# A change to a kernel

A Trainium2 kernel in Tile. Each change is traced through the code before it is run; then its result is given, and at the end why.

## The inputs

From the reference program:

~~~python
D_MODEL = 1024
BATCH = 1
SEQ = 256
DEPTH = 1
GRID_W = 64
CTX_LEN = 256
N_HEADS_M = 4
HEAD_DIM_M = 128
W_M = N_HEADS_M * HEAD_DIM_M
N_HEADS_H = 4
HEAD_DIM_H = 128
W_H = N_HEADS_H * HEAD_DIM_H
CONV_K = 3
CHUNK_M = 64
CHUNK_H = 32
N_EXPERTS = 32
TOP_K = 4
D_EXPERT = D_MODEL
SWIGLU_LIMIT = 7.0
SWIGLU_ALPHA = 1.702
MOE_BLOCK = 256
EPS = 1e-6
SPLIT_SIZES = (2 * W_M, W_M, W_M, W_H, W_H, W_H, 2 * W_H, D_MODEL, D_MODEL, 4 * N_HEADS_M)
SPLIT_POINTS = tuple(np.cumsum(SPLIT_SIZES)[:-1].tolist())
N_IN = int(sum(SPLIT_SIZES))
kernel_name = 'hybrid_mlstm_hgrn2_moe_dit'
_drawn_inputs = setup_inputs
def setup_inputs(seed: int = 0) -> dict:
    key = jax.random.key(seed)
    ks = jax.random.split(key, 32)
    nrm = jax.random.normal
    D, F, E, H = D_MODEL, D_EXPERT, N_EXPERTS, N_HEADS_M
    i_bias = 0.1 * nrm(ks[10], (DEPTH, 2, H))
    f_bias = 3.0 + 3.0 * jax.random.uniform(ks[11], (DEPTH, 2, H))
    b_in = jnp.concatenate([0.02 * nrm(ks[12], (DEPTH, N_IN - 4 * H)),
                            jnp.concatenate([i_bias, f_bias], axis=1).reshape(DEPTH, 4 * H)], axis=-1)
    return {
        'x': nrm(ks[0], (BATCH, SEQ, D)),
        'c': nrm(ks[1], (BATCH, D)),
        'ctx': nrm(ks[2], (BATCH, CTX_LEN, D)),
        'c_ctx': nrm(ks[3], (D,)),
        'w_ada': 0.5 * D ** -0.5 * nrm(ks[4], (DEPTH, D, 6 * D)),
        'b_ada': 0.02 * nrm(ks[5], (DEPTH, 6 * D)),
        'norm_mix_pre': 1.0 + 0.05 * nrm(ks[6], (DEPTH, D)),
        'norm_mix_post': 1.0 + 0.05 * nrm(ks[7], (DEPTH, D)),
        'norm_ffn_pre': 1.0 + 0.05 * nrm(ks[8], (DEPTH, D)),
        'norm_ffn_post': 1.0 + 0.05 * nrm(ks[9], (DEPTH, D)),
        'w_in': D ** -0.5 * nrm(ks[13], (DEPTH, D, N_IN)),
        'b_in': b_in,
        'conv_w': (CONV_K * CONV_K) ** -0.5 * nrm(ks[14], (DEPTH, CONV_K, CONV_K, 2 * W_M)),
        'lb_raw': 0.1 * nrm(ks[15], (DEPTH + 1, 2, W_H)),
        'm_norm': 1.0 + 0.05 * nrm(ks[16], (DEPTH, W_M)),
        'h_norm': 1.0 + 0.05 * nrm(ks[17], (DEPTH, W_H)),
        'w_pa': W_M ** -0.5 * nrm(ks[18], (DEPTH, W_M, D)),
        'w_pb': W_H ** -0.5 * nrm(ks[19], (DEPTH, W_H, D)),
        'w_out': D ** -0.5 * nrm(ks[20], (DEPTH, D, D)),
        'w_router': D ** -0.5 * nrm(ks[21], (DEPTH, D, E)),
        'b_router': 0.01 * nrm(ks[22], (DEPTH, E)),
        'w_gu': D ** -0.5 * nrm(ks[23], (DEPTH, E, D, 2 * F)),
        'b_gu': 0.02 * nrm(ks[24], (DEPTH, E, 2 * F)),
        'w_dn': F ** -0.5 * nrm(ks[25], (DEPTH, E, F, D)),
        'b_dn': 0.02 * nrm(ks[26], (DEPTH, E, D)),
    }
def setup_inputs(seed=0):
    import zlib
    import numpy as np
    out = dict(_drawn_inputs(seed))
    spreads = {}
    factors = {'norm_ffn_post': 3.786, 'lb_raw': 8.0, 'b_router': 4.083, 'b_gu': 8.0, 'b_dn': 8.0}
    for name, (base, spread) in spreads.items():
        noise = np.random.default_rng([zlib.crc32(name.encode()), seed]).standard_normal(out[name].shape)
        drawn = base * np.exp(spread * noise) if base else spread * noise
        out[name] = __import__('jax').numpy.asarray(drawn.astype(out[name].dtype))
    for name, factor in factors.items():
        out[name] = (out[name] * factor).astype(out[name].dtype)
    return out
~~~

## The kernel

This version passes the check below. Parts that the changes do not touch are left out, as marked.

~~~python
from contextlib import ExitStack
import concourse.bass as bass
import concourse.tile as tile
from concourse import mybir
from concourse._compat import with_exitstack
F32 = mybir.dt.float32
F32R = mybir.dt.float32r
BF = mybir.dt.bfloat16
I32 = mybir.dt.int32
U32 = mybir.dt.uint32
AF = mybir.ActivationFunctionType
OP = mybir.AluOpType
AX = mybir.AxisListType
PSUM = bass.MemoryType.PSUM
P = 128
D = 1024
KB = 8
T = 256
NTOK = 512
HM = 4
E = 32
CAP = 64
EPS = 1e-6
BIG = 30000.0
NEG = -1e30
LEVELS = (64, 32, 16, 8, 4, 2, 1)
NTERM = 11
MQ, MK, MV, MO = 0, 512, 1024, 1536
HQ, HI, HG, HF = 2048, 2560, 3072, 3584
GA, GB, MG = 4608, 5632, 6656
C_ID, C_TRI, C_IOT, C_ROW, C_CM = 0, 128, 256, 320, 352
C_LM = C_CM + 256
NCONST = C_LM + NTERM * 32
def _constants():
    import numpy as np
    c = np.zeros((P, NCONST), np.float32)
    p = np.arange(P)
    c[:, C_ID:C_ID + P] = np.eye(P)
    c[:, C_CM:C_CM + P] = np.where(p[:, None] <= p[None, :], 0.0, NEG)
    c[:, C_CM + P:C_CM + 2 * P] = np.where(p[:, None] >= p[None, :], 0.0, NEG)
    s = (p % 32)[:, None]
    t = np.arange(32)[None, :]
    term = 0
    for b in LEVELS[2:]:
        same = s // (2 * b) == t // (2 * b)
        c[:, C_LM + 32 * term:][:, :32] = same & (s % (2 * b) < b) & (t % (2 * b) >= b)
        c[:, C_LM + 32 * (term + 1):][:, :32] = same & (s % (2 * b) >= b) & (t % (2 * b) < b)
        term += 2
    c[:, C_LM + 32 * term:][:, :32] = s == t
    c[:, C_TRI:C_TRI + P] = p[:, None] < p[None, :]
    c[:, C_IOT:C_IOT + 64] = np.arange(64)[None, :]
    c[:, C_ROW:C_ROW + 32] = np.arange(32)[None, :]
    return c
@with_exitstack
def layer_kernel(ctx: ExitStack, tc, x, c, ctxt, c_ctx, w_ada, b_ada, n_mix_pre, n_mix_post, n_ffn_pre,
                 n_ffn_post, w_in, b_in, conv_w, lb_raw, m_norm, h_norm, w_pa, w_pb, w_out, w_router,
                 b_router, w_gu, b_gu, w_dn, b_dn, consts, out, dbg=None):
    nc = tc.nc
    x, ctxt, out = x[0], ctxt[0], out[0]
    w_ada, b_ada, w_in, b_in, conv_w = w_ada[0], b_ada[0], w_in[0], b_in[0], conv_w[0]
    w_pa, w_pb, w_out, w_router, b_router = w_pa[0], w_pb[0], w_out[0], w_router[0], b_router[0]
    w_gu, b_gu, w_dn, b_dn = w_gu[0], b_gu[0], w_dn[0], b_dn[0]
    def show(name, ap):
        if dbg is not None and name in dbg:
            nc.gpsimd.dma_start(dbg[name], ap)
    def pool(name, space=None, stack=ctx):
        kw = {} if space is None else {"space": space}
        return stack.enter_context(tc.tile_pool(name=name, bufs=1, reuse_waits="tile", **kw))
    def bcast_rows(vec, n):
        return bass.AP(tensor=vec.tensor, offset=vec.offset, ap=[[0, P], [1, n]])
    cp = pool("cp")
    keep = pool("keep")
    ident = cp.tile([P, P], F32, name="ident")
    tri = cp.tile([P, P], BF, name="tri")
    onb = cp.tile([P, P], BF, name="onb")
    idb = cp.tile([P, P], BF, name="idb")
    iot = cp.tile([P, CAP], F32, name="iot")
    ecol = cp.tile([P, E], F32, name="ecol")
    wr_sb = cp.tile([P, KB, E], F32, name="wr_sb")
    br_sb = cp.tile([P, E], F32, name="br_sb")
    eps = cp.tile([P, 1], F32, name="eps")
    yss = cp.tile([P, 16], F32, name="yss")
    nwt = cp.tile([P, 32], F32, name="nwt")
    nc.vector.memset(eps, EPS)
    nc.vector.memset(onb, 1.0)
    B_ADA, N_PRE, CV, CCTX, B_IN = 0, 48, 56, 64, 72
    CONV, LB, MN, HN = 0, 72, 88, 92
    g2n = keep.tile([P, D], F32, name="g2n")
    xr = keep.tile([P, 4 * D], F32, name="xr")
    x1, h2 = (xr[:, i * 2 * D:(i + 1) * 2 * D].rearrange("p (c d) -> p c d", c=2) for i in range(2))
    hmh = keep.tile([P, 4 * 512], F32, name="hmh")
    h_m, h_h = (hmh[:, i * D:(i + 1) * D].rearrange("p (c f) -> p c f", c=2) for i in range(2))
    xs = hmh.rearrange("p (k t) -> p k t", k=KB)
    pst = ExitStack()
    psm = pool("psm", PSUM, pst)
    front = ExitStack()
    fp = pool("fp", stack=front)
    qT = fp.tile([P, HM, T], F32, name="qT")
    kT = fp.tile([P, HM, NTOK], F32, name="kT")
    img = [fp.tile([P, 6, 66], F32, name=f"img{i}") for i in range(2)]
    cim = fp.tile([P, 258], F32, name="cim")
    xh = fp.tile([P, KB, NTOK], F32R, name="xh")
    xl = fp.tile([P, KB, NTOK], F32R, name="xl")
    msk = fp.tile([P, NCONST - C_CM], F32, name="msk")
    cmask = msk[:, 0:256].rearrange("p (d t) -> p d t", d=2)
    lmask = msk[:, 256:].rearrange("p (n t) -> p n t", t=32)
    cols = fp.tile([P, 124], F32, name="cols")
    cols2 = fp.tile([P, 96], F32, name="cols2")
    mgb = fp.tile([P, 2], F32, name="mgb")
    wmg = fp.tile([P, KB, 16], F32, name="wmg")
    bvi = fp.tile([P, 2, 512], F32, name="bvi")
    shc = fp.tile([P, 2, KB], F32, name="shc")
    scc = fp.tile([P, 2, KB], F32, name="scc")
    lb = fp.tile([P, 8], F32, name="lb")
    olb = fp.tile([P, 8], F32, name="olb")
    nb = fp.tile([P, 8], F32, name="nb")
    ss = fp.tile([P, 4], F32, name="ss")
    cs = fp.tile([P, KB, 32], F32, name="cs")
    csig = fp.tile([P, 16], F32, name="csig")
    ada_sb = fp.tile([P, 2, 512], F32, name="ada_sb")
    ringr, ringh, ringl = [front.enter_context(tc.tile_pool(name=n, bufs=b, side="right", reuse_waits="tile"))
                           for n, b in (("ringr", 2), ("ringh", 2), ("ringl", 2))]
    def raw_tile():
        return ringr.tile([P, 2048], F32, name="w", tag="w")
    st = ExitStack()
    sp = pool("sp", stack=st)
    rows = sp.tile([P, P], F32, name="rows")
    rows2 = sp.tile([P, P], F32, name="rows2")
    x_sb = x1
    mrow = sp.tile([P, 512], F32, name="mrow")
    ada_w = [sp.tile([P, 2048], F32, name=f"aw{k}") for k in range(KB)]
    nc.scalar.dma_start(ident, consts[:, C_ID:C_ID + P])
    nc.scalar.dma_start(rows[56:64], c[0].rearrange("(a b) -> a b", b=P))
    nc.scalar.dma_start(rows[64:72], c_ctx.rearrange("(a b) -> a b", b=P))
    nc.scalar.dma_start(rows[0:48], b_ada.rearrange("(a b) -> a b", b=P))
    nc.scalar.dma_start(rows[48:56], n_mix_pre[0].rearrange("(a b) -> a b", b=P))
    nc.scalar.dma_start(rows[72:124], b_in[0:6656].rearrange("(a b) -> a b", b=P))
    nc.sync.dma_start(x_sb, x.rearrange("(t p) d -> p t d", p=P))
    for k in range(KB):
        nc.sync.dma_start(ada_w[k], w_ada[k * P:(k + 1) * P, 0:2048])
    nc.scalar.dma_start(rows2[0:72], conv_w.rearrange("i j (a b) -> (i j a) b", b=P))
    nc.scalar.dma_start(rows2[72:88], lb_raw.rearrange("l d (a b) -> (l d a) b", b=P))
    nc.scalar.dma_start(rows2[88:92], m_norm[0].rearrange("(a b) -> a b", b=P))
    nc.scalar.dma_start(rows2[92:96], h_norm[0].rearrange("(a b) -> a b", b=P))
    for t_ in (mgb, ada_sb, cs):
        nc.vector.memset(t_, 0.0)
    for i in range(2):
        nc.gpsimd.memset(img[i], 0.0)
    nc.gpsimd.memset(cim, 0.0)
    def ada_load(c0, k):
        w = raw_tile()
        nc.sync.dma_start(w, w_ada[k * P:(k + 1) * P, c0:c0 + 2048])
        return w
    def ada_mm(bank, w, k):
        for j in range(4):
            nc.tensor.matmul(bank[32 * j:32 * j + 32, :], cs[:, k, :], w[:, 512 * j:512 * j + 512],
                             start=(k == 0), stop=(k == KB - 1), skip_group_check=True)
    def mm_bank():
        return psm.tile([P, 512], F32, name="mm", tag="mm", bufs=3)
    def half(w_, k0, nk, c0, n):
        def load():
            w = raw_tile()
            nc.sync.dma_start(w.rearrange("p (k f) -> p k f", f=n),
                              w_[k0 * P:(k0 + nk) * P, c0:c0 + n].rearrange("(k p) f -> p k f", p=P))
            return w
        return load
    def split(w, eng):
        hi = ringh.tile([P, 2048], F32R, name="wh", tag="wh")
        nc.scalar.copy(hi, w)
        lo = ringl.tile([P, 2048], F32R, name="wl", tag="wl")
        eng.tensor_tensor(lo, w, hi.bitcast(F32), op=OP.subtract)
        return hi, lo
    def mm3(o, l_, r_, start, stop):
        nc.tensor.matmul(o, l_[0], r_[0], start=start, stop=False)
        nc.tensor.matmul(o, l_[0], r_[1], start=False, stop=False)
        nc.tensor.matmul(o, l_[1], r_[0], start=False, stop=stop)
    tcol = psm.tile([P, 124], F32, name="tcol", tag="tr", bufs=1)
    nc.tensor.transpose(tcol, rows[0:124], ident[0:124, 0:124])
    nc.vector.tensor_copy(cols, tcol)
    nc.scalar.activation(csig, cols[:, CV:CV + 16], AF.Sigmoid)
    nc.vector.tensor_mul(cs[:, :, 0:2], cols[:, CV:CV + 16].rearrange("p (r k) -> p k r", k=KB),
                         csig.rearrange("p (r k) -> p k r", k=KB))
    tcol2 = psm.tile([P, 96], F32, name="tcol2", tag="O", bufs=1)
    nc.tensor.transpose(tcol2, rows2[0:96], ident[0:96, 0:96])
    nc.vector.tensor_copy(cols2, tcol2)
    nc.vector.tensor_sub(lb, cols2[:, LB:LB + 8], cols2[:, LB + 8:LB + 16])
    nc.scalar.activation(olb, lb, AF.Sigmoid, scale=-1.0)
    nc.scalar.activation(lb, lb, AF.Sigmoid)
    def rstd_of(dst, src, n):
        w = dst.shape[-1]
        a, t = nwt[:, 0:w], nwt[:, 16:16 + w]
        nc.vector.tensor_scalar(a, src, -0.5 / n, -0.5 * EPS, op0=OP.mult, op1=OP.add)
        nc.scalar.activation(dst, src, AF.Ln, bias=eps, scale=1.0 / n)
        nc.scalar.activation(dst, dst, AF.Exp, scale=-0.5)
        nc.vector.tensor_mul(t, dst, dst)
        nc.vector.tensor_mul(t, t, a)
        nc.vector.scalar_tensor_tensor(dst, t, 1.5, dst, op0=OP.add, op1=OP.mult)
    def tokens_T(toks, r, junk):
        sl = ss[:, 2 * r:2 * r + 2]
        for i in range(2):
            nc.scalar.activation(junk, toks[:, i], AF.Square, accum_out=sl[:, i:i + 1])
        rstd_of(sl, sl, D)
        for i in range(2):
            nc.vector.tensor_scalar(toks[:, i], toks[:, i], sl[:, i:i + 1], None, op0=OP.mult)
            for g in range(2):
                tp = psm.tile([P, 4, P], F32, name="tp", tag="A", bufs=2)
                for k in range(4):
                    nc.tensor.transpose(tp[:, k], toks[:, i, (4 * g + k) * P:(4 * g + k + 1) * P], ident)
                dst = xs[:, 4 * g:4 * g + 4, i * P:(i + 1) * P]
                if g == 0:
                    nc.vector.tensor_copy(dst, tp)
                else:
                    nc.scalar.copy(dst, tp)
    def modulate(r):
        for k in range(KB):
            sl = slice(r * T, (r + 1) * T)
            nc.vector.tensor_scalar(xh[:, k, sl], xs[:, k], scc[:, r, k:k + 1], shc[:, r, k:k + 1], op0=OP.mult,
                                    op1=OP.add)
            nc.scalar.activation(xs[:, k], xs[:, k], AF.Identity, scale=scc[:, r, k:k + 1], bias=shc[:, r, k:k + 1])
            nc.vector.tensor_sub(xl[:, k, sl], xs[:, k], xh[:, k, sl].bitcast(F32))
    tokens_T(x_sb, 0, h2[:, 0])
    bank = mm_bank()
    for k in range(KB):
        ada_mm(bank, ada_w[k], k)
    nc.vector.tensor_copy(mrow, bank)
    mt = psm.tile([P, 4, P], F32, name="mt", tag="tr", bufs=1)
    for s in range(4):
        nc.tensor.transpose(mt[:, s], mrow[:, s * P:(s + 1) * P], ident)
    mv_ = mt.rearrange("p s (j r) -> p j s r", r=32)
    sc4 = lambda a: a.rearrange("p (j s) -> p j s", s=4)
    for r in range(2):
        nc.vector.tensor_add(sc4(scc[:, r]), mv_[:, 2:4, :, r], sc4(cols[:, B_ADA + 8:B_ADA + 16]))
        nc.vector.scalar_tensor_tensor(scc[:, r], scc[:, r], 1.0, cols[:, N_PRE:N_PRE + 8], op0=OP.add, op1=OP.mult)
        nc.vector.tensor_add(sc4(shc[:, r]), mv_[:, 0:2, :, r], sc4(cols[:, B_ADA:B_ADA + 8]))
    modulate(0)
    bi = lambda col: cols[:, B_IN + col // P:B_IN + col // P + 1]
    work = []
    sig = []
    def after(instructions):
        stack = ExitStack()
        for i_ in instructions:
            stack.enter_context(tc.issue_after(i_.ins))
        return stack
    def exp_table(instructions):
        with after(instructions):
            ld = nc.scalar.preload_act_table_set("natural_log_exp_and_others")
        return after([ld])
    def step(n=1):
        for _ in range(n):
            while work:
                try:
                    next(work[0])
                    break
                except StopIteration:
                    work.pop(0)
    def blocks_T(n, *evac):
        def run(hi, lo):
            h3, l3 = (a.rearrange("p (k f) -> p k f", k=KB) for a in (hi, lo))
            for j, ev in enumerate(evac):
                def blk(j=j, ev=ev):
                    b = mm_bank()
                    cs_ = slice(j * P, (j + 1) * P)
                    for k in range(KB):
                        mm3(b[:, 0:n], (h3[:, k, cs_], l3[:, k, cs_]), (xh[:, k, 0:n], xl[:, k, 0:n]), k == 0,
                            k == KB - 1)
                    ev(b)
                yield blk
        return run
    def blocks_N(ev):
        def run(hi, lo):
            h3, l3 = (a.rearrange("p (k f) -> p k f", k=KB) for a in (hi, lo))
            for i in range(2):
                def blk(i=i):
                    b = mm_bank()
                    for c2 in range(2):
                        ts_ = slice((2 * i + c2) * P, (2 * i + c2 + 1) * P)
                        for k in range(KB):
                            mm3(b[:, c2 * 256:(c2 + 1) * 256], (xh[:, k, ts_], xl[:, k, ts_]), (h3[:, k], l3[:, k]),
                                k == 0, k == KB - 1)
                    ev(b, i)
                yield blk
        return run
    hg1 = ExitStack()
    hg2 = ExitStack()
    st.close()
    hp = pool("hp", stack=hg1)
    lf = hp.tile([P, 8, NTOK], F32, name="lf")
    kk = hp.tile([P, 8, NTOK], F32, name="kk")
    hq_ = hg2.enter_context(tc.tile_pool(name="hq_", bufs=1, side="right", reuse_waits="tile"))
    hqT = hq_.tile([P, HM, T], F32, name="hqT")
    hi_sb = hq_.tile([P, 4, 512], F32, name="hi_sb")
    scm = [hq_.tile([P, T], F32, name=f"scm{d}") for d in range(2)]
    cons1 = hq_.tile([P, T], F32, name="cons1")
    nc.gpsimd.memset(cons1, 1.0)
    nc.gpsimd.memset(scm[0], 1.0)
    nc.gpsimd.memset(scm[1], 1.0)
    nc.gpsimd.memset(scm[0][:, P:P + 1], 0.0)
    nc.gpsimd.memset(scm[1][:, P - 1:P], 0.0)
    pts = psm.tile([P, 4, P], F32, name="pts")
    nc.vector.memset(pts, 0.0)
    def ev_hq(j):
        def ev(b):
            sg = hq_.tile([P, T], F32, name="sg", tag="sg", bufs=2)
            sig.append(nc.scalar.activation(sg, b[:, 0:T], AF.Sigmoid, bias=bi(HQ + j * P)))
            nc.vector.scalar_tensor_tensor(hqT[:, j], b[:, 0:T], bi(HQ + j * P), sg, op0=OP.add, op1=OP.mult)
        return ev
    def ev_hf(r):
        def ev(b):
            sig.append(nc.scalar.activation(lf[:, r], b, AF.Sigmoid, bias=bi(HF + r * P)))
            sig.append(nc.scalar.activation(kk[:, r], b, AF.Sigmoid, bias=nb[:, r:r + 1], scale=-1.0))
        return ev
    def ev_hi(cc):
        def ev(b, i):
            nc.vector.tensor_add(hi_sb[:, 2 * i:2 * i + 2, cc * 256:(cc + 1) * 256], b.rearrange("p (c f) -> p c f", c=2),
                                 bvi[:, 1:2, cc * 256:(cc + 1) * 256].to_broadcast([P, 2, 256]))
        return ev
    def log_f(r):
        nc.scalar.activation(lf[:, r], lf[:, r], AF.Ln, scale=olb[:, r:r + 1], bias=lb[:, r:r + 1])
        nc.vector.tensor_scalar(kk[:, r], kk[:, r], olb[:, r:r + 1], None, op0=OP.mult)
    def hgrn_head(h):
        q = hqT[:, h]
        rl = (h, 4 + h)
        A = hq_.tile([P, 2, T], F32, name="A", tag="A_", bufs=1)
        nc.vector.tensor_tensor_scan(A[:, 0], scm[0], lf[:, rl[0], 0:T], 0.0, OP.mult, OP.add)
        nc.vector.tensor_tensor_scan(A[:, 1, ::-1], scm[1][:, ::-1], lf[:, rl[1], 0:T][:, ::-1], 0.0, OP.mult, OP.add)
        G = hq_.tile([P, 2, T], F32, name="G", tag="G_", bufs=1)
        nc.gpsimd.memset(G[:, 0, T - 1:T], 0.0)
        nc.gpsimd.memset(G[:, 1, 0:1], 0.0)
        one = cons1[:, 0:T - 1]
        nc.vector.tensor_tensor_scan(G[:, 0, 0:T - 1][:, ::-1], one, lf[:, rl[0], T + 1:NTOK][:, ::-1], 0.0, OP.mult, OP.add)
        nc.vector.tensor_tensor_scan(G[:, 1, 1:T], one, lf[:, rl[1], T:NTOK - 1], 0.0, OP.mult, OP.add)
        nc.scalar.activation(G, G, AF.Exp)
        for d in range(2):
            nc.gpsimd.tensor_tensor(G[:, d], G[:, d], kk[:, rl[d], T:NTOK], op=OP.mult)
        X = xr[:, 0:14 * T].rearrange("p (d l t) -> p d l t", d=2, t=T)
        Y = hq_.tile([P, 2, 4, P], F32, name="Y", tag="Y", bufs=1)
        q2 = q.rearrange("p (c t) -> p c t", c=2)
        ks = hq_.tile([P, T], F32, name="ks", tag="ks", bufs=1)
        nc.gpsimd.tensor_tensor(ks, kk[:, rl[0], 0:T], kk[:, rl[1], 0:T], op=OP.add)
        yield
        for d in range(2):
            qh, kh = (1, 0) if d == 0 else (0, 1)
            for li, B in enumerate(LEVELS):
                a4 = A[:, d].rearrange("p (n u b) -> p n u b", u=2, b=B)
                x4 = X[:, d, li].rearrange("p (n u b) -> p n u b", u=2, b=B)
                n = T // (2 * B)
                ref = a4[:, :, 0, B - 1:B] if d == 0 else a4[:, :, 1, 0:1]
                ref = ref.to_broadcast([P, n, B])
                nc.vector.tensor_sub(x4[:, :, qh], a4[:, :, qh], ref)
                nc.vector.tensor_sub(x4[:, :, kh], ref, a4[:, :, kh])
            nc.scalar.activation(X[:, d], X[:, d], AF.Exp)
            first, last = (0, 1) if d == 0 else (1, 0)
            kc = kk[:, rl[d], 0:T]
            end = A[:, d, P - 1:P] if d == 0 else A[:, d, P:P + 1]
            nc.scalar.activation(Y[:, d, 0:2], A[:, d].rearrange("p (c t) -> p c t", c=2), AF.Exp)
            nc.scalar.activation(Y[:, d, 2], A[:, d, last * P:(last + 1) * P], AF.Exp, bias=end)
            nc.scalar.activation(Y[:, d, 3], A[:, d, first * P:(first + 1) * P], AF.Exp, scale=-1.0, bias=end)
            nc.gpsimd.tensor_tensor(Y[:, d, 0:2], Y[:, d, 0:2], q2, op=OP.mult)
            nc.gpsimd.tensor_tensor(Y[:, d, 2], Y[:, d, 2], q2[:, last], op=OP.mult)
            nc.gpsimd.tensor_tensor(Y[:, d, 3], Y[:, d, 3], kc[:, first * P:(first + 1) * P], op=OP.mult)
            yield
        for d in range(2):
            qh, kh = (1, 0) if d == 0 else (0, 1)
            kc = kk[:, rl[d], 0:T]
            for li, B in enumerate(LEVELS):
                x4 = X[:, d, li].rearrange("p (n u b) -> p n u b", u=2, b=B)
                q4 = q.rearrange("p (n u b) -> p n u b", u=2, b=B)
                k4 = kc.rearrange("p (n u b) -> p n u b", u=2, b=B)
                eng = nc.gpsimd if d == 1 and li >= 3 else nc.vector
                eng.tensor_tensor(x4[:, :, qh], x4[:, :, qh], q4[:, :, qh], op=OP.mult)
                eng.tensor_tensor(x4[:, :, kh], x4[:, :, kh], k4[:, :, kh], op=OP.mult)
        tr = psm.tile([P, 2, 2, P], F32, name="trh", tag="tr", bufs=1)
        for d in range(2):
            for ch in range(2):
                nc.tensor.transpose(tr[:, d, ch], G[:, d, ch * P:(ch + 1) * P], ident)
        kt = hq_.tile([P, 2, 2, P], F32, name="kt", tag="kt", bufs=1)
        nc.scalar.activation(kt, tr, AF.Identity)
        hs = slice(h * P, (h + 1) * P)
        yield
        so = psm.tile([P, 2, P], F32, name="so", tag="O", bufs=1)
        for d in range(2):
            for ch in range(2):
                nc.tensor.matmul(so[:, d], kt[:, d, ch], hi_sb[:, 2 + ch, hs], start=(ch == 0), stop=(ch == 1))
        s0 = hq_.tile([P, 2, P], F32, name="s0", tag="s0", bufs=1)
        nc.scalar.activation(s0, so, AF.Identity)
        nc.tensor.matmul(pts[:, 1], Y[:, 0, 3], Y[:, 0, 1], start=True, stop=True)
        nc.tensor.matmul(pts[:, 2], Y[:, 1, 3], Y[:, 1, 0], start=True, stop=True)
        for ch in range(2):
            blk = pts[:, 3 * ch]
            xl_ = lambda d, li, a, n: X[:, d, li, ch * P + a:ch * P + a + n]
            nc.tensor.matmul(blk[0:64, 64:128], xl_(0, 0, 0, 64), xl_(0, 0, 64, 64), start=True, stop=True)
# ... lines 392 to 398 left out
        pt = hq_.tile([P, 4, P], F32, name="pt", tag="pt", bufs=1)
        nc.scalar.activation(pt, pts, AF.Identity)
        for ch in range(2):
            db = psm.tile([P, NTERM, 32], F32, name="db", tag="A", bufs=2)
# ... lines 403 to 410 left out
            dm = hq_.tile([P, NTERM, 32], F32, name="dm", tag="dm", bufs=1)
            nc.vector.tensor_mul(dm, db, lmask)
            ds_ = hq_.tile([P, 32], F32, name="ds_", tag="ds_", bufs=2)
# ... lines 414 to 418 left out
        for ch in range(2):
            o = psm.tile([P, P], F32, name="ho_", tag="O", bufs=1)
# ... lines 421 to 450 left out
    M = {}
    def mlstm_pool():
        hg1.close()
        M["stack"] = ExitStack()
        mp = M["mp"] = pool("mp", stack=M["stack"])
        M["v"] = mp.tile([P, 4, HM, P + 1], F32, name="v_sb")
        nc.gpsimd.memset(M["v"][:, :, :, P:P + 1], 1.0)
        M["one"] = mp.tile([R36, NTOK], F32, name="cone")
        nc.gpsimd.memset(M["one"], 1.0)
        for n in ("gi", "gf", "ga", "gb"):
            M[n] = mp.tile([R36, NTOK], F32, name=n + "_")
        M["gcol"] = mp.tile([P, 8, R36], F32, name="gcol")
    def gates():
# ... lines 464 to 467 left out
        wz = mp.tile([P, KB, P], F32R, name="wz", tag="wt0")
        wzl = mp.tile([P, KB, P], F32R, name="wzl", tag="wt1")
# ... lines 470 to 498 left out
        tg = psm.tile([P, 8, R36], F32, name="tg", tag="tr", bufs=1)
        for i, src in enumerate((gi, gb_)):
            for ch in range(4):
                nc.tensor.transpose(tg[:, 4 * i + ch], src[:, ch * P:(ch + 1) * P], ident[0:R36, 0:R36])
        nc.scalar.activation(gcol[:, 0:4], tg[:, 0:4], AF.Identity)
        nc.scalar.activation(gcol[:, 4:8], tg[:, 4:8], AF.Exp)
    def silu_qk():
        sg = hq_.tile([P, 2, NTOK], F32, name="csg", tag="Y")
        n_ = 0
        for h in range(HM):
            for a, n, sc in ((qT[:, h], T, float(P) ** -0.5), (kT[:, h], NTOK, None)):
                g = sg[:, n_ % 2, 0:n]
                n_ += 1
                sig.append(nc.scalar.activation(g, a, AF.Sigmoid))
                if sc is None:
                    nc.vector.tensor_mul(a, a, g)
                else:
                    nc.vector.scalar_tensor_tensor(a, a, sc, g, op0=OP.mult, op1=OP.mult)
    def ev_v(cc):
        def ev(b, i):
            bv = bvi[:, 0:1, cc * 256:(cc + 1) * 256].rearrange("p o (h d) -> p o h d", d=P)
            for c2 in range(2):
                nc.vector.tensor_add(M["v"][:, 2 * i + c2, 2 * cc:2 * cc + 2, 0:P],
                                     b[:, c2 * 256:(c2 + 1) * 256].rearrange("p (h d) -> p h d", d=P), bv[:, 0])
        return ev
    def g_col(d, kind, is_ctx, ch, h):
        if d == 0:
            i = ch if is_ctx else 2 + ch
        else:
            i = 2 + ch if is_ctx else ch
        return M["gcol"][:, 4 * kind + i, 32 * d + h:32 * d + h + 1]
    def mlstm_head(h):
        mp, ga_, v_sb = M["mp"], M["ga"], M["v"]
        sA = psm.tile([P, 2, T], F32, name="sA", tag="A", bufs=2)
        sB = psm.tile([P, 2, T], F32, name="sB", tag="A", bufs=2)
# ... lines 534 to 537 left out
        mb = psm.tile([P, 2, T], F32, name="mb", tag="tr", bufs=1)
# ... lines 539 to 542 left out
        nm = mp.tile([P, 2, T], F32, name="nm", tag="nm", bufs=1)
        nc.scalar.activation(nm, mb, AF.Identity)
        nx = mp.tile([P, 2, 3, P], F32, name="nx", tag="nx", bufs=1)
# ... lines 546 to 550 left out
        W = []
        for d in range(2):
            wt = mp.tile([P, 7, P], F32, name="wt", tag=f"wt{d}", bufs=1)
# ... lines 554 to 556 left out
            lo, hi = ((4, 6), (6, 7)) if d == 0 else ((4, 5), (5, 7))
            for ch, (a, z) in enumerate((lo, hi)):
                exps.append(nc.scalar.activation(wt[:, a:z], nx[:, d, a - 4:z - 4], AF.Exp, bias=g_col(d, 0, False, ch, h)))
            nc.vector.tensor_mul(wt[:, 0:4], wt[:, 0:4], sA.rearrange("p a (c t) -> p (a c) t", c=2))
# ... lines 561 to 569 left out
        for tch in range(2):
            o = psm.tile([P, 2, P + 1], F32, name="mo_", tag="O", bufs=1)
            for d in range(2):
# ... lines 573 to 576 left out
                else:
                    terms += [(4, 0), (5, 1)] if tch == 0 else [(6, 1)]
                for n, (blk, vch) in enumerate(terms):
                    nc.tensor.matmul(o[:, d], wt[:, blk], v_sb[:, vch, h], start=(n == 0), stop=(n == len(terms) - 1))
            den = mp.tile([P, 2], F32, name="den", tag="den", bufs=2)
            dn2 = mp.tile([P, 2], F32, name="dn2", tag="dn2", bufs=2)
# ... lines 583 to 592 left out
    L = {}
    def late_pool():
        hg2.close()
        L["stack"] = ExitStack()
        lp = L["pool"] = L["stack"].enter_context(tc.tile_pool(name="late", bufs=1, side="right", reuse_waits="tile"))
        L["moh"] = lp.tile([P, 2, HM, T], F32, name="gmoh")
        L["mo"], L["hg"] = L["moh"][:, 0], L["moh"][:, 1]
        L["ga"], L["gb"] = (xr[:, i * 2 * D:(i + 1) * 2 * D].rearrange("p (k t) -> p k t", t=T) for i in range(2))
        L["aT"] = lp.tile([P, 2, 2, HM, T], F32R, name="aT")
        for n in ("g1n", "a2"):
            L[n] = lp.tile([P, D], F32, name=n)
        L["s2"] = ada_sb.rearrange("p a b -> p (a b)")
    def ada_rest():
        for i in range(8):
            nc.gpsimd.dma_start(ada_sb[32 * (i % 4):32 * (i % 4) + 1, i // 4, :],
                                b_ada[2048 + 512 * i:2560 + 512 * i].rearrange("(a b) -> a b", a=1))
        for hf in range(2):
            b = mm_bank()
            for k in range(KB):
                ada_mm(b, ada_load(2048 + 2048 * hf, k), k)
                if k % 4 == 3:
                    step()
            nc.vector.tensor_add(ada_sb[:, hf], ada_sb[:, hf], b)
    def ada_rows():
# ... lines 617 to 619 left out
        for i, (n, vec) in enumerate((("g1n", n_mix_post[0]), ("s2", None), ("a2", n_ffn_pre[0]), ("g2n", n_ffn_post[0]))):
            dst = g2n if n == "g2n" else L[n]
            nc.sync.dma_start(dst, bass.AP(tensor=dr.tensor, offset=dr.offset + 1024 * i, ap=[[0, P], [1, D]]))
            if vec is not None:
                nrm = M["mp"].tile([P, D], F32, name="nrm", tag="wt1")
# ... lines 625 to 629 left out
    def ev_gate(n, c0, blk):
        def ev(b):
            nc.scalar.activation(L[n][:, blk], b[:, 0:T], AF.Identity, bias=bi(c0 + blk * P))
        return ev
    units = []
    def unit(load, run, before=None, after_=None):
        units.append((load, run, before, after_))
    def win(c0):
        return half(w_in, 0, KB, c0, 256)
    def ctx_tokens():
        tokens_T(ctmp[:, 0:2], 1, ctmp[:, 2])
        modulate(1)
# ... lines 642 to 650 left out
    def to_hgrn():
        silu_qk()
        estack.append(exp_table(sig))
        for r in (0, 4, 1, 5, 2, 6, 3, 7):
            log_f(r)
        work.extend(hgrn_head(h) for h in range(HM))
    for cc in range(2):
        unit(win(HI + 256 * cc), blocks_N(ev_hi(cc)), None if cc else to_hgrn, ada_rest if cc else None)
    def to_mlstm():
        step(100)
        mlstm_pool()
        work.append(gates())
        step(2)
    for cc in range(2):
        unit(win(MV + 256 * cc), blocks_N(ev_v(cc)), None if cc else to_mlstm)
    def to_late():
        step(100)
        work.extend(mlstm_head(h) for h in range(HM))
        late_pool()
        ada_rows()
# ... lines 671 to 678 left out
    def prep(u):
        n_split[0] += 1
        w = u[0]()
        return split(w, nc.gpsimd if n_split[0] % 3 == 0 else nc.vector)
# ... lines 683 to 685 left out
    def small_loads():
# ... lines 687 to 689 left out
        nc.sync.dma_start(wmg, w_in[:, MG:MG + 16].rearrange("(k p) f -> p k f", p=P))
        for g, (col, pp) in enumerate(((0, 0), (0, 32), (1, 0), (1, 32))):
            nc.sync.dma_start(mgb[pp:pp + 4, col:col + 1],
                              b_in[MG + 4 * g:MG + 4 * g + 4].rearrange("(a b) -> a b", b=1))
        tmp = hq_.tile([P, 352], F32, name="tmp", tag="Y")
# ... lines 695 to 700 left out
        nc.sync.dma_start(br_sb, bcast_rows(b_router, E))
    for i, u in enumerate(units):
        if u[2]:
            u[2]()
# ... lines 705 to 724 left out
    hj = M["mp"].tile([P, 4 * P], F32, name="hj", tag="nm")
# ... lines 726 to 731 left out
    rstd_of(hss, hss, P)
    estack.pop().close()
    sg2 = []
    with after(exps[-8:]):
# ... lines 736 to 744 left out
    for i, (src, gate, nrm) in enumerate(((h_m, gmo, MN), (h_h, ghg, HN))):
        for h in range(HM):
            tr = psm.tile([P, 2, P], F32, name="tra", tag="A", bufs=2)
# ... lines 748 to 757 left out
    for q_ in range(2):
        (ah, al), (bh, bl) = [[a.rearrange("p (k f) -> p k f", k=HM) for a in m] for m in mcur]
        for j in range(4):
            blk = 4 * q_ + j
            cs_ = slice(j * P, (j + 1) * P)
            b = mm_bank()
            for i, (h_, l_) in enumerate(((ah, al), (bh, bl))):
                for k in range(HM):
                    mm3(b[:, i * T:(i + 1) * T], (h_[:, k, cs_], l_[:, k, cs_]), (aT[i][0][:, k], aT[i][1][:, k]),
# ... lines 767 to 775 left out
    for q_ in range(4):
        w = merges[4 + q_]()
        if q_ < 2:
            hl_ = [r_.tile([P, 2048], F32R, name="wo", tag=t_) for r_, t_ in ((ringh, "wh"), (ringl, "wl"))]
# ... lines 780 to 787 left out
    ys2 = M["mp"].tile([P, 2, 2], F32, name="ys2")
    yj = M["mp"].tile([P, 512], F32, name="yj", tag="gf")
# ... lines 790 to 815 left out
    scr = rt.tile([P, 4 * 512], F32, name="scr")
    h2T = scr.rearrange("p (k t) -> p k t", k=KB)
    hb = [rt.tile([P, 2, D], BF, name=f"hb{i}") for i in range(3)]
    bgu = rt.tile([P, 512], F32, name="bgu")
    lg = rt.tile([P, 2, E], F32, name="lg")
    top = rt.tile([P, 2, 8], F32, name="top")
    idx = rt.tile([P, 2, 8], U32, name="idx")
    idf = rt.tile([P, 2, 8], F32, name="idf")
    tw = rt.tile([P, 2, 4], F32, name="tw")
    tsm = rt.tile([P, 2], F32, name="tsm")
    eq = rt.tile([P, 2, 4, E], F32, name="eq")
    wsel = rt.tile([P, 2, E], F32, name="wsel")
    big = rt.tile([P, 2, E], F32, name="big")
    mbf = rt.tile([P, 2, E], BF, name="mbf")
    R = rt.tile([P, 2, E], F32, name="R")
    cnt = rt.tile([P, E], I32, name="cnt")
    cmax = rt.tile([P, 1], I32, name="cmax")
# ... lines 833 to 835 left out
    lp = psm.tile([P, 2, E], F32, name="lp", tag="O", bufs=1)
    for ch in range(2):
        sl = slice(ch * P, (ch + 1) * P)
        for g in range(2):
            tr = psm.tile([P, 4, P], F32, name="trr", tag="A", bufs=2)
# ... lines 841 to 860 left out
    rk = psm.tile([P, 3, E], F32, name="rk", tag="tr", bufs=1)
# ... lines 862 to 874 left out
    for ch in range(2):
        nc.scalar.activation(tw[:, ch], top[:, ch, 0:4], AF.Exp, bias=tsm[:, ch:ch + 1])
    estack.pop().close()
    nc.vector.tensor_reduce(tsm, tw, AX.X, OP.add)
    nc.vector.reciprocal(tsm, tsm)
# ... lines 880 to 883 left out
    wtp = psm.tile([E, T], F32, name="wtp", tag="mm", bufs=3)
# ... lines 885 to 894 left out
    NR = 9
    order = list(range(NR))
    n_chunk = [0]
    def chunk():
        n_chunk[0] += 1
        i = order[(n_chunk[0] - 1) % len(order)]
        return wring.tile([P, 4096], F32, name="wc", tag=f"c{i}")
    def sum_bias():
        bdn = scr[0:E, D:2 * D]
        nc.gpsimd.dma_start(bdn, b_dn)
        for ch in range(2):
            for hf in range(2):
                b = pm.tile([P, 512], F32, name="b", tag="sc", bufs=2)
                nc.tensor.matmul(b, wT[:, ch * P:(ch + 1) * P], bdn[:, hf * 512:hf * 512 + 512], start=True, stop=True)
                nc.scalar.activation(acc[:, ch, hf * 512:hf * 512 + 512], b, AF.Identity)
# ... lines 910 to 923 left out
    def gather(e, n=CAP):
        G = P // n
        oh = mo.tile([P, 2, n], BF, name="oh", tag=f"oh{n}", bufs=2 if n == CAP else 1)
        for ch in range(2):
            nc.vector.tensor_scalar(oh[:, ch], iot[:, 0:n], R[:, ch, e:e + 1], None, op0=OP.is_equal)
        xp = pm.tile([P, KB, n], F32, name="xp", tag="xp")
# ... lines 930 to 937 left out
        else:
            xg = mo.tile([P, KB, CAP], F32, name="xg", tag="xg", bufs=2)
        nc.scalar.activation(xg, xp, AF.Identity)
        op_ = pm.tile([P, T], BF, name="op_", tag="ot")
# ... lines 942 to 944 left out
        ohT = mo.tile([P, T], F32, name="ohT", tag=f"ohT{n}", bufs=2 if n == CAP else 1)
        nc.vector.tensor_copy(ohT, op_)
        return xg, ohT
    def gate_up(e, gu, xg, n=CAP, between=()):
        G = P // n
        W = D // G
        banks = [pm.tile([P, 512], F32, name=t, tag=t)[:, 0:W] for t in ("pg", "pu")]
# ... lines 952 to 971 left out
    def act_T(u, n=CAP):
        G = P // n
        J = KB // G
        tp = pm.tile([P, J, G, n], F32, name="tpa", tag="tpa")
        for j in range(J):
            nc.tensor.transpose(tp[:, j].rearrange("p g c -> p (g c)"), u[:, j * P:(j + 1) * P], ident)
        aT_ = hm4[2 if n == CAP else 3][:, 0:J * P].rearrange("p (j g c) -> p j g c", j=J, g=G)
        nc.scalar.activation(aT_, tp, AF.Identity)
        return aT_
    def down_mm(dn, aT_, hf, n=CAP):
        G = P // n
        J = KB // G
        b = pm.tile([P, 512], F32, name="dn", tag="dn")
        for j in range(J):
            for g in range(G):
                i = J * g + j
                nc.tensor.matmul(b[n * g:n * g + n, :], aT_[:, j, g], dn[i // 4][:, i % 4, hf * 512:hf * 512 + 512],
                                 start=(j == 0), stop=(j == J - 1), skip_group_check=True)
        nc.scalar.activation(hm4[hf], b, AF.Identity)
    def scatter(e, ohT, hf):
        for ch in range(2):
            s = pm.tile([P, 512], F32, name="sc", tag="sc", bufs=2)
            nc.tensor.matmul(s, ohT[:, ch * P:(ch + 1) * P], hm4[hf], start=True, stop=True)
            dst = acc[:, ch, hf * 512:hf * 512 + 512]
            nc.vector.scalar_tensor_tensor(dst, s, wsel[:, ch, e:e + 1], dst, op0=OP.mult, op1=OP.add)
    def more_slots(e, gu, dn, first):
        nc.vector.tensor_scalar(R[:, :, e], R[:, :, e], -float(first), None, op0=OP.add)
        xg, ohT = gather(e, 32)
        aT_ = act_T(gate_up(e, gu, xg, 32), 32)
        for hf in range(2):
            down_mm(dn, aT_, hf, 32)
            scatter(e, ohT, hf)
    def down_last(e, dn, aT_, ohT):
        b = pm.tile([P, 512], F32, name="dn", tag="dn")
# ... lines 1006 to 1012 left out
        for ch in range(2):
            for hf in range(2):
                ps_ = slice(64 * hf, 64 * hf + 64)
                s = pm.tile([P, 512], F32, name="sc", tag="sc", bufs=2)
# ... lines 1017 to 1020 left out
    def count(src):
        return nc.values_load(src, min_val=0, max_val=T)
    nxt = gather(0)
    prev = None
    for e in range(E):
# ... lines 1026 to 1043 left out
        prev = (e, dn, aT_, ohT)
    order = [i for n, i in enumerate(order) if n not in ((6 * E - 1) % NR, (6 * E - 2) % NR)]
    with tc.If(count(cmax[0:1, 0:1]) > 2 * CAP):
        for e in range(E):
# ... lines 1048 to 1053 left out
    for ch in range(2):
# ... lines 1055 to 1061 left out
        nc.sync.dma_start(out[ch * P:(ch + 1) * P], x1[:, ch])
    estack.pop().close()
    moe.close()
_INS = ["x", "c", "ctx", "c_ctx", "w_ada", "b_ada", "norm_mix_pre", "norm_mix_post", "norm_ffn_pre", "norm_ffn_post",
        "w_in", "b_in", "conv_w", "lb_raw", "m_norm", "h_norm", "w_pa", "w_pb", "w_out", "w_router", "b_router",
        "w_gu", "b_gu", "w_dn", "b_dn"]
_OUTS = [((1, 256, 1024), "float32")]
def kernel(**inputs):
# ... lines 1070 to 1076 left out
    for name in _INS + ["consts"]:
        a = _constants() if name == "consts" else _np.ascontiguousarray(inputs[name])
        arrays[f"in_{name}_dram"] = a
        args.append(nc.dram_tensor(f"in_{name}_dram", a.shape, _mybir.dt.from_np(a.dtype), kind="ExternalInput").ap())
    for i, (shape, dtype) in enumerate(_OUTS):
        dt = _mybir.dt.from_np(_np.dtype(dtype))
        args.append(nc.dram_tensor(f"out_{i}_dram", shape, dt, kind="ExternalOutput").ap())
# ... lines 1084 to 1088 left out
~~~

## The check

Each version is built for the chip and then run in the instruction-level simulator with its race detector on. The run must end, and the outputs must be finite and agree with the reference within bounds. A version can fail by a data race, a semaphore race, a deadlock, NaN or inf, wrong values, a read of memory that it has not written, or a refusal by the build. The simulator fills memory that was never written with NaN and refuses most reads of bytes that still belong to an earlier tile. Tile gives a tile its slot at its first write; tiles of one tag take their slots in the order in which the code first writes them, while other ready work may be reordered; a deadlock over slots is found when the kernel is built. The race detector takes semaphore waits and drains, with what follows from them, as order. Queue order serves between TensorE's matmuls and transposes, except in the row-tile case below; on another engine it does not order a compute instruction's write after an earlier compute instruction's read, whatever the distance. It also counts as data races, when nothing orders them, two engines on one PSUM bank and 32-partition quadrant, reads included; two matmuls from different row tiles of one tiling mode into one bank and quadrant; and two Pool instructions in which different Q7 cores both read or both write the same 16 partitions, the cores being counted from each operand's start partition. A wait on an engine's compute instruction covers its earlier compute instructions. Most reads of SBUF or PSUM bytes last written under another tensor's name are refused, padding included.

## Change 1, to the kernel above

~~~diff
--- before.py
+++ after.py
@@ -80,7 +80,7 @@
     br_sb = cp.tile([P, E], F32, name="br_sb")
     eps = cp.tile([P, 1], F32, name="eps")
     yss = cp.tile([P, 16], F32, name="yss")
-    nwt = cp.tile([P, 32], F32, name="nwt")
+    nwt = [cp.tile([P, w], F32, name="nwt") for w in (1,) * 12 + (16,) * 2 + (2,) * 4]
     nc.vector.memset(eps, EPS)
     nc.vector.memset(onb, 1.0)
     B_ADA, N_PRE, CV, CCTX, B_IN = 0, 48, 56, 64, 72
@@ -188,7 +188,7 @@
     nc.scalar.activation(lb, lb, AF.Sigmoid)
     def rstd_of(dst, src, n):
         w = dst.shape[-1]
-        a, t = nwt[:, 0:w], nwt[:, 16:16 + w]
+        a, t = (nwt.pop()[:, 0:w] for _ in range(2))
         nc.vector.tensor_scalar(a, src, -0.5 / n, -0.5 * EPS, op0=OP.mult, op1=OP.add)
         nc.scalar.activation(dst, src, AF.Ln, bias=eps, scale=1.0 / n)
         nc.scalar.activation(dst, dst, AF.Exp, scale=-0.5)
~~~

### Trace

1. Hunks, no judgement.
 - Hunk 1: `nwt` changes from one tile `[P, 32]` in pool `cp` to a list of 18 tiles, all `name="nwt"`, with no `tag` and no `bufs`. The widths in list order are twelve of 1, two of 16 and four of 2.
 - Hunk 2: in `rstd_of`, `a` and `t` stop being column ranges of one tile. They become two tiles popped from the end of the list, each cut to `[:, 0:w]`.
 - No PSUM bank, explicit semaphore or engine changes.

2. Do the widths agree with the calls? `pop()` takes from the end.
 - First trip: `tokens_T(x_sb, 0, h2[:, 0])` calls `rstd_of(sl, sl, D)` with `sl = ss[:, 0:2]`, so w = 2. It takes two of the four width-2 tiles.
 - Second trip: `ctx_tokens` calls `tokens_T(ctmp[:, 0:2], 1, ctmp[:, 2])`, again w = 2, and takes the other two.
 - Middle trip: `rstd_of(hss, hss, P)` falls on the two width-16 tiles. The line that makes `hss` is left out. The old layout put `t` at column 16 of 32, so w was at most 16.
 - The last twelve serve six calls of w = 1. Those calls are left out, so their count cannot be confirmed here.
 In Python, `a, t = (nwt.pop()[:, 0:w] for _ in range(2))` unpacks two values from a generator, which is legal, and the list is a closure variable that is only mutated. Nothing in the printed calls contradicts the shapes.

3. Which slots do the 18 tiles get? The pool is `cp = pool("cp")`, and `pool` passes `bufs=1`. A tile without a tag or an `offset=` takes its tag from its name, and tiles of one tag share `bufs` slots sized to the largest. The printed code agrees with this: sibling tiles without a tag from one call that must live together have distinct names, as in `name=f"aw{k}"`, `name=f"img{i}"`, `name=f"scm{d}"` and `name=n + "_"`. Here the variable name and the given name are both "nwt" for every member of the comprehension. So all 18 tiles have tag "nwt" and one slot among them, 16 fp32 columns (64 bytes) wide before padding. Space shrinks or stays the same, so the room in SBUF is not in question.

4. Can one slot serve `a` and `t`? Run the first call, w = 2, with a = tile 17 and t = tile 16:
 - `nc.vector.tensor_scalar(a, src, ...)` is the first write of tile 17, which takes the only slot.
 - `Ln` and `Exp` on the Scalar engine write `dst`; they touch neither tile.
 - `nc.vector.tensor_mul(t, dst, dst)` is the first write of tile 16. It needs the slot of tag "nwt", so it must wait until tile 17 is released.
 - `nc.vector.tensor_mul(t, t, a)` reads tile 17. Release of tile 17 depends on all its accessors, this one included.
 - That same instruction also reads tile 16, so it depends on the first write of `t`.
 The chain closes: the first write of `t` waits for the release of `a`; that release waits for `tensor_mul(t, t, a)`; and that instruction waits for the first write of `t`.

5. Could another order escape this? Placing `t` first would need `tensor_mul(t, dst, dst)` ahead of `tensor_scalar(a, ...)`. Tiles of one tag are first written in code order, so that swap is not open. Even with it, `a` would wait for the release of `t`, whose later accesses include the same multiply and `scalar_tensor_tensor(dst, t, 1.5, dst, ...)`. The cycle therefore holds in either order. `reuse_waits="tile"` is a setting of how waits on reuse are placed; it adds no second slot in the printed code.

6. Would the remaining places fail differently? Operands are fp32 in SBUF on the Vector engine, as before, and `a` and `t` are each written under their own tile before being read. A stale read or a NaN would need the slot to be handed over while `a` is live, but the wait on its release prevents that. The width-16 and width-1 pairs contain the same two-live-tiles pattern, so they would stick in the same way if reached.

7. Weighing. The decisive fact is one slot under tag "nwt" with two tiles live across `tensor_mul(t, t, a)`. It is met at the first `tokens_T` call, on every schedule, before any numeric result exists. A shortage or excess of tiles in the left-out w = 1 calls is only possible, not shown, and ranks lower. The forecast is that slot allocation finds no progress at the first write of `t`, and that the build reports a deadlock.

Verdict before the run: it deadlocks (chance of passing: 4 in 100).

### Result

The version deadlocked.

~~~text
DeadlockException: Deadlock detected!
Tile nwt_87 (needed by I-186, InstTensorTensor from kernel.py::195) is waiting for a slot of tag 'nwt' (without tag= or offset=, a tile's tag is its name) of pool 'cp' (bufs=1); all of that tag's slots are held by nwt_88.
Tile G_1609 (needed by I-1610, InstMemset from kernel.py::327) is waiting for a slot of tag 'G_' of pool 'hq_' (bufs=1); all of that tag's slots are held by G_1164.
Tile wh_377 (needed by I-378, InstTensorCopy from kernel.py::169) is waiting for a slot of tag 'wh' (without tag= or offset=, a tile's tag is its name) of pool 'ringh' (bufs=2); all of that tag's slots are held by wh_308, wh_315.
Tile w_587 (needed by I-588, InstDMACopy from kernel.py::163) is waiting for a slot of tag 'w' (without tag= or offset=, a tile's tag is its name) of pool 'ringr' (bufs=2); all of that tag's slots are held by w_375, w_437.
If the tiles on a line above must be live at the same time, raise bufs= for their tag or give some of them another tag.
  line 1084, in kernel: with _tile.TileContext(nc) as tc:
~~~

## Why change 1 failed

Another version passed the same check. Against the failing version:

~~~diff
--- before.py
+++ after.py
@@ -80,7 +80,7 @@
     br_sb = cp.tile([P, E], F32, name="br_sb")
     eps = cp.tile([P, 1], F32, name="eps")
     yss = cp.tile([P, 16], F32, name="yss")
-    nwt = [cp.tile([P, w], F32, name="nwt") for w in (1,) * 12 + (16,) * 2 + (2,) * 4]
+    nwt = [cp.tile([P, w], F32, name=f"nwt{i}") for i, w in enumerate((1,) * 12 + (16,) * 2 + (2,) * 4)]
     nc.vector.memset(eps, EPS)
     nc.vector.memset(onb, 1.0)
     B_ADA, N_PRE, CV, CCTX, B_IN = 0, 48, 56, 64, 72
~~~

The list comprehension makes 18 tiles, all with `name="nwt"`, in pool `cp`, whose helper passes `bufs=1`. The message states the rule that decides the case: without `tag=` or `offset=` a tile's tag is its name. So all 18 share one slot.

`a, t = (nwt.pop()[:, 0:w] for _ in range(2))` then needs two of them live together. `nc.vector.tensor_scalar(a, src, ...)` takes the slot. `nc.vector.tensor_mul(t, dst, dst)` is the first write of `t` and must wait until `a` is released. That release needs `nc.vector.tensor_mul(t, t, a)`, the last access of `a`, which itself needs `t` written. The wait closes on itself.

The message shows this as `nwt_87`, needed by I-186, an InstTensorTensor, waiting while `nwt_88` holds the slot. The tiles are popped from the end, so the later-made one is written first. The lines on `G_`, `wh` and `w` are likely work stalled behind it; those lines stand unchanged in the passing version.

In the kernel before the change, one tile `[P, 32]` held both column ranges, so no second slot was needed. The repair's `name=f"nwt{i}"` gives each tile its own tag and slot, which cures the cycle.

On a chip. The build stops while the instructions are being ordered, so no program exists and nothing reaches a chip.

The trace in hindsight. Step 4 decided it: it followed the first call, w = 2, to the cycle between the first write of `t` and the release of `a`. Step 3 supplied the single slot from the name; the message confirms that rule in words.



Step 2 left the number of w = 1 calls open, since those lines are left out. The passing version keeps the same 18 widths, so its completed run settles that the list does not run short. Step 2 also rested the width of `hss` on the old layout. Step 5 guessed at the effect of `reuse_waits="tile"`; the message shows `bufs=1` and no second slot. The message also lists waits on `G_`, `wh` and `w`, which the trace did not foresee.

To carry over. When one scratch tile is split into several made in a comprehension, check whether their names or tags differ: in a `bufs=1` pool, two tiles of one name, without `tag=`, `offset=` or a `bufs=` of their own, that an instruction uses together cannot both get a slot.
